# Conditioned block with scan, Fourier and gated branches, split-fp32 matmuls

A Trainium2 kernel in raw Bass, and a series of changes to it. Each change is traced through the code, then its result is given.

SP streams weight units through the four slots of `wslot`. For each unit ACT rounds a high part into `whi`, DVE (Pool for ten early units) puts the residual in `wlo`, and PE multiplies both into the PSUM tensors `ac` and `ss`. The counters `w_hi`, `w_lo` and `w_used` order each unit's rounding, use and reuse, and `ac_free` hands accumulator banks back to PE. Phases 0 to 7 cover the convolution and state scan in batches of eight groups, the gated units, the Fourier mix and three merges. Phase 8 multiplies by `w_out` in four column blocks `cb`, alternating between `ac` and `ss`, while ACT sums squares into `ssq` and DVE scales by `GG` into `Og`. DVE then applies the normalisation and adds `x`, and SP stores the output in pieces counted by `o_done`.

## The inputs

The reference program's inputs, by name, type and shape:

~~~text
x: float32 [1, 512, 2048]
c: float32 [1, 2048]
ctx: float32 [1, 256, 2048]
c_ctx: float32 [2048]
w_ada: float32 [1, 2048, 6144]
b_ada: float32 [1, 6144]
g_pre: float32 [1, 2048]
g_post: float32 [1, 2048]
w_in: float32 [1, 2048, 14336]
conv_w: float32 [1, 3, 1024]
ssm_lam_re: float32 [1, 2, 64, 64]
ssm_lam_im: float32 [1, 2, 64, 64]
ssm_log_dt: float32 [1, 2, 64]
ssm_b_re: float32 [1, 2, 64, 64, 16]
ssm_b_im: float32 [1, 2, 64, 64, 16]
ssm_c_re: float32 [1, 2, 64, 16, 64]
ssm_c_im: float32 [1, 2, 64, 16, 64]
ssm_d: float32 [1, 1024]
glu_wa: float32 [1, 1024, 1024]
glu_wb: float32 [1, 1024, 1024]
fourier_w: float32 [1, 1024, 1024]
proj_a: float32 [1, 1024, 2048]
proj_b: float32 [1, 1024, 2048]
proj_c: float32 [1, 1024, 2048]
w_out: float32 [1, 2048, 2048]
~~~

## The kernel

This version passes the check below. Parts that the changes do not touch are left out, as marked.

~~~python
import math
import numpy as np
import concourse.bass as bass
from concourse import mybir
F32 = mybir.dt.float32
F32R = mybir.dt.float32r
I32 = mybir.dt.int32
ALU = mybir.AluOpType
ACT = mybir.ActivationFunctionType
D = 2048
T = 512
TC = 256
GRID = 64
W = 1024
H, P, G = 16, 64, 64
FG, FGW = 4, 256
EPS = 1e-6
KD, KW = D // 128, W // 128
TT, CT = T // 128, TC // 128
L = 8
NC, NX = TC // L, T // L
NQ = NC + NX
TU = TC + T
GB = 128 // H
NB = G // GB
PB = GB // 2
COL = dict(xa=0, ba=W, ca=2 * W, za=3 * W, u=4 * W, zb=5 * W, f=6 * W, zc=7 * W, gl=8 * W)
NSLOT = 4
TAB = 2 * (L + 1) * 2 * GB + 2 * 2 * GB * H
GC = 256
UNIT = 8
UFIRST = 8
V_BADA, V_GPRE, V_CONV, V_C, V_CC, V_END = 0, 32, 48, 72, 88, 104
class Count:
    def __init__(self, eng, sem):
        self.eng, self.sem, self.n, self.added = eng, sem, 0, 0
    def add(self, ins):
        ins.then_inc(self.sem, 1)
        self.n = self.n + 1
        self.added += 1
        return self.n
    def wait(self, n=None):
        self.eng.wait_ge(self.sem, self.n if n is None else n)
    def link(self, ins):
        self.add(ins)
        self.wait()
def repeat(eng, n, body, counts=(), peel=0, tail=0):
    starts = [c.n for c, _ in counts]
    for i in range(peel):
        body(i)
    if peel < n - tail:
        with eng.Fori(peel, n - tail) as i:
            for (c, per), s in zip(counts, starts):
                c.n = i * per + s
            body(i)
    for (c, per), s in zip(counts, starts):
        c.n = s + (n - tail) * per
    for i in range(n - tail, n):
        body(i)
def sl(i, size):
    return bass.ds(i * size, size)
def program(nc, x, c, ctx, c_ctx, w_ada, b_ada, g_pre, g_post, w_in, conv_w, lam_re, lam_im, log_dt,
# ... lines 63 to 68 left out
    top = nc.sbuf_usable_end
    def at(name, shape, off, dt=F32):
        n = int(np.prod(shape[1:])) * 4
        assert off + n <= top, (name, off, n, top)
        return nc.alloc_sbuf_tensor_at(name, shape, dt, offset=off)
    class Region:
        def __init__(self, start):
            self.p = start
        def __call__(self, name, shape, dt=F32):
            t = at(name, shape, self.p, dt)
            self.p += int(np.prod(shape[1:])) * 4
            self.p = (self.p + 31) // 32 * 32
            return t
# ... lines 82 to 113 left out
    V = r("V", [128, 2, GB, L * H])
# ... lines 115 to 117 left out
    VT = r("VT", [128, 2, GB, 128])
    Z = at("Z", [128, 2, 2, PB, NQ], r.p - 2 * GB * 128 * 4)
    M = r("M", [128, GB, 128])
    Tl = r("Tl", [16, GB, 15 * H])
    U = r("U", [128, GB, NQ])
    S = r("S", [128, 2, 2, PB, NQ])
    PH = r("PH", [128, 2, 2, PB, NQ])
    X = r("X", [128, 2, PB, 2, NX])
    B2 = r("B2", [128, 2, GB, H])
    C2 = r("C2", [128, 2, GB, H])
    yo_at = r.p
    yo = r("yo", [128, T])
    xas = r("xas", [128, T])
    cv = r("cv", [128, T])
    cy = r("cy", [128, T])
    sg = r("sg", [128, T])
    yt = r("yt", [NX, GB * 128])
    Elo_at = r.p
    Elo = r("Elo", [128, 2, 64, 16])
    Ehi = r("Ehi", [128, 2, 64, NQ // 16])
    dd = r("dd", [H, GB, H])
    hch = at("hch", [128, KD, TC], abr_at, F32R)
    drow = at("drow", [G, L, H], abr_at)
    junk = at("junk", [128, D], abr_at + KD // 2 * TC * 4)
    last4 = (KD - 4) * T * 4
    ring = [at(f"ring{n}", [128, 2, 2, 512], off)
# ... lines 144 to 150 left out
    ZN = r("ZN", [128, 7, 2, P])
# ... lines 152 to 195 left out
    ones = r("ones", [128, 128])
    pp = at("pp", [128, 2, TT, FGW], r.p)
    gwt = r("gwt", [128, 4, GC])
    gacc = r("gacc", [128, GC])
    xr = at("xr", [128, TT, D], hx_at)
    Og = at("Og", [128, TT, D], hxl_at)
    r = Region(abr_at)
    GG = r("GG", [128, D])
    gpart = r("gpart", [128, D])
    grow = r("grow", [1, D])
    baro = r("baro", [1, D])
    gate_dram = nc.dram_tensor("gate_dram", (128, D), F32, kind="Internal").ap()
    tab_dram = nc.dram_tensor("tab_dram", (128, NB * TAB), F32, kind="Internal").ap()
    fw_dram = nc.dram_tensor("fw_dram", (W, W), F32, kind="Internal").ap()
    u_dram = nc.dram_tensor("u_dram", (128, NB * TU), F32, kind="Internal").ap()
    y_dram = nc.dram_tensor("y_dram", (128, NB * T), F32, kind="Internal").ap()
    ss = nc.alloc_psum_tensor("ss", [128, 4, 512], F32)
    ac = nc.alloc_psum_tensor("ac", [128, 4, 512], F32)
    sem = nc.alloc_semaphore
    ada_in, u_out, gw_in = ([sem(f"{name}{i}") for i in range(n)]
                            for name, n in (("ada_in", 4), ("u_out", 4), ("gw_in", 4)))
# ... lines 217 to 229 left out
        sem, "m_in x_done y_ps sig_done bc2 fw_out um_ps uc_free".split())
    zeroed, y128_ps, mix_done, tab_out, tab_in, u_in, yt_cp, yb_ps, yb_cp, y_out, y_in = map(
        sem, "zeroed y128_ps mix_done tab_out tab_in u_in yt_cp yb_ps yb_cp y_out y_in".split())
    ht_done, hh_done, w_hi, w_lo, hit_done, hl_done, hs_done, b2_done, ba_done = map(
        sem, "ht_done hh_done w_hi w_lo hit_done hl_done hs_done b2_done ba_done".split())
    ml_done, o_free, gate_used, gate_out, a_done, m_done, ge_in, ge_th, gl_sig = map(
        sem, "ml_done o_free gate_used gate_out a_done m_done ge_in ge_th gl_sig".split())
    gl_done, pw_done, p_cp, p_ps, dft_in, zc_sig, gb_ps, gg_done, gp_in = map(
        sem, "gl_done pw_done p_cp p_ps dft_in zc_sig gb_ps gg_done gp_in".split())
    sq_done, o_done, xr_in, out_s, gpr_ps = map(
        sem, "sq_done o_done xr_in out_s gpr_ps".split())
    win = lambda col, n: [(w_in, 0, col, n), (w_in, 1024, col, n)]
    ph_u = (2, lambda i: [q for j in range(2) for q in win(COL["u"] + 512, (i, 2, j))])
    ph_conv = (NB, lambda i: [q for k in ("xa", "ca", "ba", "za") for q in win(COL[k], (i, 1, 0))])
    def ph_merge(branch, mat):
        return (KD // 4, lambda i: [q for j in range(4) for q in
                                    win(COL["gl"] + branch * D, (i, 4, j)) + [(mat, 0, 0, (i, 4, j))]])
    ph_glu = (KW // 4, lambda i: [q for j in range(4) for q in win(COL["zb"], (i, 4, j))
                                  + [(glu_wa, 0, 0, (i, 4, j)), (glu_wb, 0, 0, (i, 4, j))]])
    ph_f = (KW // 4, lambda i: [q for j in range(4) for q in win(COL["f"], (i, 4, j))])
# ... lines 250 to 253 left out
    ACCS = (4, 4, 8, 12, 8, 4, 8, 8)
# ... lines 255 to 257 left out
    MIX = FG
    def freed(eng, k, i, a):
        eng.wait_ge(ac_free[a % 4], i * (ACCS[k] // 4) + ((A0[k] + a) // 4 + 1
                                                         + (MIX if k >= 6 and a % 4 < 2 else 0)))
    def unit(k, i, j):
        per = len(stream[k][1](0)) if k < 8 else 8
        return i * per + (U0[k] + j), (U0[k] + j) % NSLOT, \
            i * (per * 16 // NSLOT) + ((U0[k] + j) // NSLOT + 1) * 16
# ... lines 266 to 268 left out
    def _(sp):
# ... lines 270 to 277 left out
        def first_unit(u):
            if u >= NSLOT:
                sp.wait_ge(w_used, u - (NSLOT - 1))
            sp.dma_start(wslot[:, u % NSLOT, :].rearrange("p (k c) -> p k c", k=2),
                         w_in[u * 256:(u + 1) * 256, COL["u"]:COL["u"] + 512]
                         .rearrange("(k p) c -> p k c", p=128)).then_inc(w_in_s[u % NSLOT], 16)
        for t in range(TT):
            sp.dma_start(xn[:, t, :], x[0, t * 128:(t + 1) * 128, :]).then_inc(x_in[t], 16)
# ... lines 286 to 331 left out
        def tab_load(b):
            if not isinstance(b, int):
                sp.compute_val(b * (TAB * 4))
            if not isinstance(b, int) or b:
                sp.wait_ge(cp_done, b)
            sp.dma_start(tab[:, :], tab_dram[:, bass.ds(b * TAB, TAB)]).then_inc(tab_in, 16)
# ... lines 338 to 346 left out
        def y_store(b):
            if not isinstance(b, int):
                sp.compute_val(b * (T * 4))
            sp.wait_ge(yb_cp, b + 1)
            sp.dma_start(y_dram[:, bass.ds(b * T, T)], yo[:, :]).then_inc(y_out, 16)
# ... lines 352 to 381 left out
        for k, (turns, units) in list(enumerate(stream))[1:]:
            per = len(units(0))
            def body(i):
                for j, (mat, row, col, (ii, m, jj)) in enumerate(units(i)):
# ... lines 386 to 393 left out
                    sp.dma_start(wslot[:, s, :].rearrange("p (k c) -> p k c", k=UNIT),
                                 mat[row:row + 1024, bass.ds(cc, 128)]
                                 .rearrange("(k p) c -> p k c", p=128)).then_inc(w_in_s[s], 16)
                    if k == 1 and j % 2 == 0 and j < 6 and isinstance(i, int) and i == 0:
                        u_store(5 + j // 2)
# ... lines 399 to 407 left out
                    if k == 5 and j == 2 and isinstance(i, int):
                        sp.wait_ge(gate_used, D // GC * KD)
                        sp.dma_start(gate_dram[:, D - GC:D], gacc[:, :]).then_inc(gate_out, 16)
                    if k in (2, 4) and j % 3 == 2:
# ... lines 412 to 419 left out
            if k == 5:
                sp.wait_ge(fw_out, 32 * FG)
                sp.wait_ge(w_used, U0[5])
                sp.dma_start(dftw[:, :, :], dft_w.rearrange("(k p) c -> p k c", p=128)).then_inc(dft_in, 16)
                sp.dma_start(dftt[:, :, :, :], dft_t.rearrange("a (k p) c -> p a k c", p=128)).then_inc(dft_in, 16)
        for cb in range(4):
            for j in range(8):
                u = U0[-1] + cb * 8 + j
                sp.wait_ge(w_used, u - (NSLOT - 1))
                sp.dma_start(wslot[:, u % NSLOT, :].rearrange("p (k c) -> p k c", k=2),
                             w_out[j * 256:(j + 1) * 256, cb * 512:(cb + 1) * 512]
                             .rearrange("(k p) c -> p k c", p=128)).then_inc(w_in_s[u % NSLOT], 16)
                if cb == 0 and j == 3:
                    sp.wait_ge(w_used, U0[-1])
                    sp.wait_ge(gate_out, 16 * (D // GC))
                    sp.dma_start(grow[0:1, :], g_post[0:1, :]).then_inc(gp_in, 16)
                    sp.dma_start(baro[0:1, :], b_ada[0:1, 2 * D:3 * D]).then_inc(gp_in, 16)
                    sp.dma_start(gpart[:, :], gate_dram[:, :]).then_inc(gp_in, 16)
            if cb == 1:
                for t in range(TT):
                    sp.dma_start(xr[:, t, :], x[0, t * 128:(t + 1) * 128, :]).then_inc(xr_in, 16)
        for n in range(2 * TT):
            t, w = n // 2, slice(n % 2 * D // 2, (n % 2 + 1) * D // 2)
            sp.wait_ge(o_done, n + 1)
            sp.dma_start(out[0, t * 128:(t + 1) * 128, w], Og[:, t, w]).then_inc(out_s, 16)
        sp.wait_ge(out_s, 16 * 2 * TT)
    @blk.gpsimd
    def _(pool):
        st = Count(pool, pool_s)
        g = nc.gpsimd
        st.link(g.memset(ident[:, :], 0.0))
        g.affine_select(out=ident[:, :], in_=ident[:, :], compare_op=ALU.not_equal, fill=1.0, base=0,
                        pattern=[[-1, 128]], channel_multiplier=1).then_inc(id_done, 1)
        def lo(k, i, j):
            u, s, _ = unit(k, i, j)
            pool.wait_ge(w_hi, u + 1)
            g.tensor_tensor(wlo[:, s, :], wslot[:, s, :], whi[:, (U0[k] + j) % 2, :].bitcast(F32), ALU.subtract)\
                .then_inc(w_lo, 1)
        pool.wait_ge(w_lo, UFIRST)
        for j in range(10):
            lo(0, 0, j)
    @blk.tensor
    def _(pe):
# ... lines 463 to 465 left out
        tr(ss[:, 0, 0:V_END], vrow[:, :], ident[0:V_END, 0:V_END])
        tr(ss[:, 1, 0:G], drow[:, :, :].rearrange("n l h -> n (l h)"), ident[0:G, 0:G]).then_inc(vec_ps, 1)
        pe.wait_ge(cs_done, 1)
        def ada(n):
# ... lines 470 to 501 left out
        def w_of(buf, u, r, m):
            return buf[:, (r % 2) * 512 + m * 128:(r % 2) * 512 + (m + 1) * 128]
        def x_piece(q, r, ms):
            k, u = 4 * q + r, 2 * q + r // 2
            pe.wait_ge(h_done, 6 * q + r + 1)
            pe.wait_ge(w_hi, u + 1)
            for m in ms:
                w = w_of(whi[:, u % 2, :], u, r, m)
# ... lines 510 to 582 left out
        def product(k, i, j, nu, a, rhs, mid=None):
# ... lines 584 to 587 left out
            for v in range(nu):
                u, s, arrived = unit(k, i, j + v)
                h = (U0[k] + j + v) % 2
                pe.wait_ge(w_hi, u + 1)
                for q in range(UNIT):
                    w = whi[:, h, q * 128:(q + 1) * 128]
                    xh, xl = rhs(v * UNIT + q)
                    mm(ac[:, bank, :], w, xh, start=(v == 0 and q == 0), stop=False)
                    mm(ac[:, bank, :], w, xl, start=False, stop=False)
                pe.wait_ge(w_lo, u + 1)
                for q in range(UNIT):
                    last = mm(ac[:, bank, :], wlo[:, s, q * 128:(q + 1) * 128], rhs(v * UNIT + q)[0],
# ... lines 600 to 603 left out
        def u_turn(i):
            for j in range(2):
                for a in (2 * j, 2 * j + 1):
                    pe.wait_ge(ac_free[a], i + 1)
                for v in range(2):
                    u, s, _ = unit(0, i, 2 * j + v)
                    pe.wait_ge(w_hi, u + 1)
                    for q in range(UNIT):
                        n = v * UNIT + q
# ... lines 613 to 617 left out
                        mm(ac[:, 2 * j + 1, 0:TC], w, hcl[:, n, :], start=False, stop=False)
                    pe.wait_ge(w_lo, u + 1)
                    for q in range(UNIT):
                        n = v * UNIT + q
# ... lines 622 to 625 left out
                    last.then_inc(w_used, 1)
                    if i == 0 and v == 0:
                        (p0_b, p0_c)[j]()
        for i in range(2):
            u_turn(i)
        def y_back(b):
            pe.wait_ge(yt_cp, 1)
            pe.wait_ge(yt_cp, b)
            for l in range(L):
                last = tr(ss[:, 3, l * NX:(l + 1) * NX],
                          yt[:, l * 128:(l + 1) * 128], ident[0:NX, 0:NX])
            last.then_inc(yb_ps, 1)
        def conv_turn(b):
            first = isinstance(b, int) and b == 0
            product(1, b, 0, 2, 0, xs_of, mid=None if first else (lambda: y_back(b)))
            pe.wait_ge(v_done, b + 1)
            for d in range(2):
                if d and not first:
                    pe.wait_ge(yb_cp, b)
                for g in range(GB):
                    last = tr(ss[:, 2 * d + g // 4, (g % 4) * 128:(g % 4 + 1) * 128], V[:, d, g, :], ident[:, :])
                last.then_inc(vt_ps, 1)
            product(1, b, 2, 2, 1, xs_of)
            pe.wait_ge(u_in, b * (16 * L) + 16 * L)
            for d in range(2):
                pe.wait_ge(vt_cp, 2 * b + 1 + d)
                for g in range(GB):
                    last = mm(ss[:, 2 * d + g // 4, (g % 4) * NQ:(g % 4 + 1) * NQ], VT[:, d, g, :], U[:, g, :],
                              start=True, stop=True)
                last.then_inc(s_ps, 1)
            product(1, b, 4, 2, 2, xs_of)
            pe.wait_ge(s_cp, 2 * b + 2)
            pe.wait_ge(cp_done, b + 1)
            for n in range(4):
                for dq in range(4):
                    d, g = dq // 2, 4 * (dq % 2) + n
                    at0 = (L - 1) * H if d == 0 else 0
                    cp0 = 0 if d == 0 else H
                    last = mm(ss[32 * dq:32 * dq + H, 0, n * 128:(n + 1) * 128],
                              V[:, d, g, at0:at0 + H], Cp[:, d, g, cp0:cp0 + L * H], start=True, stop=True)
            last.then_inc(k_ps, 1)
            product(1, b, 6, 2, 3, xs_of)
            pe.wait_ge(t_add, b + 1)
            pe.wait_ge(x_done, b + 1)
            pe.wait_ge(m_in, b * 128 + 128)
            for g in range(GB):
                o = ss[0:NX, g // 4, (g % 4) * 128:(g % 4 + 1) * 128]
                mm(o, U[:, g, NC:NQ], M[:, g, :], start=True, stop=False)
                mm(o, X[:, 0, g // 2, g % 2, :], Cp[:, 0, g, H:(L + 1) * H], start=False, stop=False)
                last = mm(o, X[:, 1, g // 2, g % 2, :], Cp[:, 1, g, 0:L * H], start=False, stop=True)
            last.then_inc(y_ps, 1)
        repeat(pe, NB, conv_turn, peel=1)
        y_back(NB)
        def merge(k, ready):
            def body(i):
                for j in range(4):
                    product(k, i, 3 * j, 2, 2 * j, xs_of)
                    if j == 0:
                        pe.wait_ge(*ready)
                    product(k, i, 3 * j + 2, 1, 2 * j + 1, ba_of)
            repeat(pe, KD // 4, body)
# ... lines 687 to 696 left out
        def f_turn(i):
            for j in range(4):
                product(5, i, 2 * j, 2, j, xs_of)
# ... lines 700 to 728 left out
        def fw_turn(i):
            for j in range(4):
                product(6, i, 3 * j, 2, 2 * j, xs_of)
                if j == 0:
                    pe.wait_ge(mix_done, 1)
                product(6, i, 3 * j + 2, 1, 2 * j + 1, b2_of)
        repeat(pe, KW // 4, fw_turn)
        merge(7, (ba_done, 2 * KW))
        for cb in range(4):
            acc = (ac, ss)[cb % 2]
            if cb == 1:
                pe.wait_ge(gg_done, 2)
            for j in range(8):
                u, s, _ = unit(8, cb, j)
                pe.wait_ge(w_hi, u + 1)
                pe.wait_ge(w_lo, u + 1)
                if cb == 0:
                    pe.wait_ge(ml_done, 2 * j + 2)
                for t in range(TT):
                    if j == 0 and cb == 0:
                        pe.wait_ge(ac_free[t], A0[8] // 4 + (MIX if t < 2 else 0))
                    if j == 0 and cb > 1:
                        pe.wait_ge(o_free, 4 * (cb - 2) + t + 1)
                    for q in range(2):
                        kk = 2 * j + q
                        mh, ml = (m[:, kk, t * 128:(t + 1) * 128] for m in (mhi, mlo))
                        wh, wl = whi[:, u % 2, q * 512:(q + 1) * 512], wlo[:, s, q * 512:(q + 1) * 512]
                        mm(acc[:, t, :], mh, wh, start=(kk == 0), stop=False)
                        mm(acc[:, t, :], mh, wl, start=False, stop=False)
                        last = mm(acc[:, t, :], ml, wh, start=False, stop=(kk == KD - 1))
                    if j == 7 and t < 3:
                        last.then_inc(ac_done, 1)
                last.then_inc(w_used, 1)
                if cb == 0 and j == 5:
                    pe.wait_ge(gp_in, 48)
                    for q in range(4):
                        mm(ss[:, q, :], ones[:, :], gpart[:, q * 512:(q + 1) * 512], start=True, stop=False)
                        last = mm(ss[:, q, :], ones[0:1, :], baro[0:1, q * 512:(q + 1) * 512], start=False, stop=True)
                    last.then_inc(gb_ps, 1)
                if cb == 0 and j == 6:
                    pe.wait_ge(gg_done, 1)
                    for q in range(4):
                        last = mm(ss[:, q, :], ones[0:1, :], grow[0:1, q * 512:(q + 1) * 512], start=True, stop=True)
                    last.then_inc(gpr_ps, 1)
    @blk.scalar
    def _(act):
        st = Count(act, act_s)
        a = nc.scalar.activation
        cp = lambda o, i, scale=1.0: nc.scalar.activation(o, i, ACT.Copy, scale=scale)
        for rr, src in ((V_C, c[0:1, :]), (V_CC, c_ctx.rearrange("(a n) -> a n", a=1)), (V_BADA, b_ada[0:1, 0:2 * D]),
                        (V_GPRE, g_pre[0:1, :]), (V_CONV, conv_w)):
            n = src.shape[0] * src.shape[1] // 128
            act.dma_start(vrow[rr:rr + n, :], src.rearrange("a (r p) -> (a r) p", p=128)).then_inc(vec_in, 16)
# ... lines 782 to 786 left out
        act.wait_ge(vec_cp, 1)
        a(small[:, 0:32], vecs[:, V_C:V_END], ACT.Sigmoid).then_inc(sg_done, 1)
        toks = [xn[:, t, :] for t in range(TT)] + [cn[:, t, :] for t in range(CT)]
        def rows_cp(q):
            act.wait_ge(ada_used, 8 * q + 8)
            cp(rows[:, :], ss[:, 2, :]).then_inc(row_cp, 1)
        def high(q, n):
            act.wait_ge(ht_done, 6 * q + n + 1)
            o = hxh[:, 4 * q + n, :] if n < 4 else \
                hch[:, 4 * q + 2 * n - 8:4 * q + 2 * n - 6, :].rearrange("p k t -> p (k t)")
            cp(o, htmp[:, n % 3, :]).then_inc(hh_done, 1)
        def hi_first(u):
            if u >= 2:
                act.wait_ge(w_used, u - 1)
            act.wait_ge(w_in_s[u % NSLOT], 16 * (u // NSLOT + 1))
            cp(whi[:, u % 2, :], wslot[:, u % NSLOT, :]).then_inc(w_hi, 1)
        def hi(k, i, j):
            u, s, arrived = unit(k, i, j)
            act.wait_ge(w_used, u - 1)
            act.wait_ge(w_in_s[s], arrived)
            cp(whi[:, (U0[k] + j) % 2, :], wslot[:, s, :]).then_inc(w_hi, 1)
        for t in range(TT):
            act.wait_ge(x_in[t], 16)
            st.link(a(junk[:, :], toks[t], ACT.Square, accum_out=small[:, 32 + t:33 + t]))
        act.wait_ge(var_done, 1)
        a(small[:, 46:50], small[:, 40:44], ACT.Sqrt).then_inc(rt_done, 1)
        act.wait_ge(rs_done, 1)
        for t in range(TT):
            cp(toks[t], toks[t], small[:, 52 + t:53 + t]).then_inc(y_done, 1)
        rows_cp(0)
        act.wait_ge(zn_done, 1)
# ... lines 818 to 823 left out
        for t in range(TT, TT + CT):
            st.link(a(junk[:, :], toks[t], ACT.Square, accum_out=small[:, 32 + t:33 + t]))
        act.wait_ge(var_done, 2)
        a(small[:, 50:52], small[:, 44:46], ACT.Sqrt).then_inc(rt_done, 1)
        act.wait_ge(rs_done, 2)
        for t in range(TT, TT + CT):
            cp(toks[t], toks[t], small[:, 52 + t:53 + t]).then_inc(y_done, 1)
        high(0, 4)
        rows_cp(1)
# ... lines 833 to 845 left out
        for m in range(4):
            act.wait_ge(um_ps, m + 1)
            cp(u_of(m)[:, :, NC:NQ], places(ac[:, m, :])).then_inc(ac_free[m], 1)
        hi(0, 0, 0)
        hi(0, 0, 1)
        for m in range(4):
            cp(u_of(m)[:, :, 0:NC], places(ss[:, m // 2, (m % 2) * TC:(m % 2 + 1) * TC])).then_inc(uc_free, 1)
        def raw_b():
            act.wait_ge(p0_ps, 2)
# ... lines 855 to 858 left out
        def swapped_b():
            act.wait_ge(p0_cp, 2)
            cp(Brw2[0:64, :, :], B1[64:128, :, :], -1.0)
            cp(Brw2[64:128, :, :], B1[0:64, :, :]).then_inc(brw_done, 1)
# ... lines 863 to 872 left out
        for n in range(4):
# ... lines 874 to 882 left out
            if n == 1:
                raw_c(range(H // 2, H))
            act.wait_ge(w_used, U0[0] + 2 * n + 2)
            act.wait_ge(u_out[n], 16)
            cp(u_of(n)[:, :, 0:NC], places(ac[:, 2 * j + 1, 0:TC])).then_inc(ac_free[2 * j + 1], 1)
            act.wait_ge(ac_free[2 * j + 1], i + 2)
            cp(u_of(n)[:, :, NC:NQ], places(ac[:, 2 * j, :])).then_inc(ac_free[2 * j], 1)
        def turned_tables(b):
            act.wait_ge(tab_in, b * 16 + 16)
            if not (isinstance(b, int) and b == 0):
                act.wait_ge(v_done, b)
                act.wait_ge(cp_done, b)
            for T2, T1, sign in ((B2, tB1, -1.0), (C2, tC1, 1.0)):
                s1, s2 = T1[64:128], T1[0:64]
                cp(T2[0:64].rearrange("p d g h -> p (d g) h"), s1, sign)
                last = cp(T2[64:128].rearrange("p d g h -> p (d g) h"), s2, 1.0 if sign < 0 else -1.0)
            last.then_inc(bc2, 1)
        def y_cols(b):
            act.wait_ge(y_ps, b)
            cp(yt[:, :].rearrange("c (l g h) -> c g l h", g=GB, l=L),
               ss[0:NX, 0:2, :].rearrange("c q (g l h) -> c (q g) l h", l=L, h=H)).then_inc(yt_cp, 1)
        def y_rows(b):
            act.wait_ge(yb_ps, b)
            if not (isinstance(b, int) and b == 1):
                act.wait_ge(y_out, b * 16 - 16)
            cp(yo[:, :], ss[:, 3, :]).then_inc(yb_cp, 1)
        def conv_turn(b):
            first = isinstance(b, int) and b == 0
            if not first:
                y_cols(b)
            hi(1, b, 2)
            if not first:
                y_rows(b)
            hi(1, b, 3)
            act.wait_ge(w_used, b * 8 + (U0[1] + 2))
            if first:
                for m in range(4):
                    act.wait_ge(u_out[m], 32)
            cp(xas[:, :], ac[:, 0, :]).then_inc(ac_free[0], 1)
            if not first:
                act.wait_ge(x_done, b)
            for d in range(2):
                act.wait_ge(vt_ps, 2 * b + (d + 1))
                for q in range(2):
                    last = cp(VT[:, d, 4 * q:4 * q + 4, :], ss[:, 2 * d + q, :].rearrange("p (g c) -> p g c", g=4))
                last.then_inc(vt_cp, 1)
            hi(1, b, 4)
            hi(1, b, 5)
            for d in range(2):
                act.wait_ge(s_ps, 2 * b + (d + 1))
                for ri in range(2):
                    for s in range(2):
                        src = ss[64 * ri:64 * ri + 64, 2 * d:2 * d + 2, 0:4 * NQ].rearrange(
                            "p q (l s c) -> p q l s c", l=2, s=2)[:, :, :, s, :]
                        dst = S[64 * s:64 * s + 64, ri, d, :, :].rearrange("p (q l) c -> p q l c", q=2)
                        if d == 0:
                            last = cp(dst, src)
                        else:
                            cp(dst[:, :, :, 0:NC], src[:, :, :, NC - 1::-1])
                            last = cp(dst[:, :, :, NC:NQ], src[:, :, :, NQ - 1:NC - 1:-1])
                last.then_inc(s_cp, 1)
            hi(1, b, 6)
            hi(1, b, 7)
            act.wait_ge(k_ps, b + 1)
            if not first:
                act.wait_ge(m_in, b * 128)
            for q in range(2):
                back = ss[64 + 32 * q:64 + 32 * q + H, 0, :].rearrange("p (g c) -> p g c", g=4)
                forth = ss[32 * q:32 * q + H, 0, :].rearrange("p (g c) -> p g c", g=4)
                cp(Tl[:, 4 * q:4 * q + 4, 0:128], back)
                last = cp(Tl[:, 4 * q:4 * q + 4, 128:240], forth[:, :, H:128])
            last.then_inc(t_cp, 1)
            act.wait_ge(t_add, b + 1)
            if not first:
                act.wait_ge(y_ps, b)
            for j in range(L):
                act.dma_start(M[H * j:H * j + H, :, :], Tl[:, :, (L - 1 - j) * H:(L - 1 - j) * H + 128])\
                   .then_inc(m_in, 16)
            if not (isinstance(b, int) and b == NB - 1):
                turned_tables(b + 1)
            hi(1, b, 8)
            hi(1, b, 9)
            act.wait_ge(w_used, b * 8 + (U0[1] + 8))
            if not first:
                act.wait_ge(a_done, b)
            a(sg[:, :], ac[:, 3, :], ACT.Sigmoid).then_inc(sig_done, 1)
# ... lines 969 to 979 left out
        def merge(k):
            def body(i):
                for j in range(4):
                    hi(k, i, 3 * j + 2)
                    hi(k, i, 3 * j + 3)
                    act.wait_ge(w_used, i * 12 + (U0[k] + 3 * j + 2))
                    if j:
                        freed(act, k, i, 2 * j - 1)
                    elif not isinstance(i, int) or i:
                        freed(act, k, i - 1, 7)
                    a(gsig[:, :], ac[:, (2 * j) % 4, :], ACT.Sigmoid).then_inc(ac_free[(2 * j) % 4], 1)
                    hi(k, i, 3 * j + 4)
                    if k == 2 and j % 2:
                        act.wait_ge(ge_in, i * 2 + (j + 1) // 2)
                        a(gtm1[:, :], gtm1[:, :], ACT.Tanh, scale=math.sqrt(2.0 / math.pi)).then_inc(ge_th, 1)
            repeat(act, KD // 4, body, peel=1)
        merge(2)
        def glu_turn(i):
            for j in range(4):
                hi(3, i, 4 * j + 2)
                hi(3, i, 4 * j + 3)
                act.wait_ge(w_used, i * 16 + (U0[3] + 4 * j + 2))
                if j or not isinstance(i, int) or i:
                    act.wait_ge(gl_done, i * 4 + j)
                a(gsig[:, :], ac[:, (3 * j) % 4, :], ACT.Sigmoid).then_inc(gl_sig, 1)
                hi(3, i, 4 * j + 4)
                hi(3, i, 4 * j + 5)
                act.wait_ge(w_used, i * 16 + (U0[3] + 4 * j + 4))
                a(gtm1[:, :], ac[:, (3 * j + 2) % 4, :], ACT.Sigmoid).then_inc(ac_free[(3 * j + 2) % 4], 1)
        freed(act, 2, 3, 7)
# ... lines 1010 to 1013 left out
        def f_turn(i):
            for j in range(4):
                hi(5, i, 2 * j + 2)
                hi(5, i, 2 * j + 3)
                act.wait_ge(w_used, i * 8 + (U0[5] + 2 * j + 2))
                cp(fT[:, bass.ds(i * (4 * T) + j * T, T)], ac[:, j, :]).then_inc(ac_free[j], 1)
        repeat(act, KW // 4, f_turn)
# ... lines 1021 to 1023 left out
        for gr in range(FG + 1):
            if gr < FG:
# ... lines 1026 to 1030 left out
                cp(pp[:, gr % 2, :, 129:FGW], half[:, :, 129:FGW])
                cp(p128[:, :, 32 * gr:32 * gr + 1], half[:, :, 128:129]).then_inc(p_cp, 1)
            if gr:
                act.wait_ge(pw_done, 2 * gr - 1)
                act.wait_ge(ac_free[1], A0[6] // 4 + gr - 1)
                cp(gsig[:, :], ac[:, 0, :]).then_inc(ac_free[0], 1)
        def fw_turn(i):
            for j in range(4):
                hi(6, i, 3 * j + 2)
                hi(6, i, 3 * j + 3)
                act.wait_ge(w_used, i * 12 + (U0[6] + 3 * j + 2))
                if j:
                    freed(act, 6, i, 2 * j - 2)
                elif not isinstance(i, int) or i:
                    freed(act, 6, i - 1, 6)
                a(gsig[:, :], ac[:, (2 * j) % 4, :], ACT.Sigmoid).then_inc(zc_sig, 1)
                hi(6, i, 3 * j + 4)
        act.wait_ge(ac_free[1], A0[6] // 4 + MIX)
        repeat(act, KW // 4, fw_turn, peel=1)
        freed(act, 6, 1, 6)
        merge(7)
        for cb in range(4):
            for j in range(2, 10):
                if cb * 8 + j < 32:
                    hi(8, cb, j)
            if cb == 0:
                act.wait_ge(ml_done, KD)
            for t in range(TT):
                if t < 3:
                    act.wait_ge(ac_done, 3 * cb + t + 1)
                else:
                    act.wait_ge(w_used, U0[-1] + 8 * cb + 8)
                if cb or t:
                    act.wait_ge(sq_done, 4 * cb + t)
                a(gtm2[:, :], (ac, ss)[cb % 2][:, t, :], ACT.Square, accum_out=ssq[:, 4 * t + cb:4 * t + cb + 1])\
                    .then_inc(sq_done, 1)
        act.wait_ge(var_done, 3)
        a(small[:, 46:50], small[:, 40:44], ACT.Sqrt).then_inc(rt_done, 1)
    @blk.vector
    def _(dve):
        st = Count(dve, dve_s)
        v = nc.vector
        tt, ts_, stt, cpy = v.tensor_tensor, v.tensor_scalar, v.scalar_tensor_tensor, v.tensor_copy
        link = st.link
        v.memset(ss[:, 2, :], 0.0)
        st.link(v.memset(small[:, :], 0.0))
        dve.wait_ge(vec_ps, 1)
        cpy(dtab[:, :], ss[:, 1, 0:G])
        cpy(vecs[:, :], ss[:, 0, 0:V_END]).then_inc(vec_cp, 1)
        dve.wait_ge(vec_cp, 1)
        halves = ident[:, :].rearrange("p (kk h c) -> p kk h c", kk=2, h=2)
# ... lines 1082 to 1084 left out
        tt(cs[:, :, :].rearrange("p k two -> p two k"), vecs[:, V_C:V_END].rearrange("p (two k) -> p two k", two=2),
           small[:, 0:32].rearrange("p (two k) -> p two k", two=2), ALU.mult).then_inc(cs_done, 1)
        MAGIC = 1.5 * 2.0 ** 23
        def nearest(o, i, scale):
            link(ts_(o, i, scale, MAGIC, ALU.mult, ALU.add))
            link(ts_(o, o, MAGIC, None, ALU.subtract))
# ... lines 1091 to 1108 left out
        exp(a6, a0, a1, a2, a3, a4, ei[:, :])
        def rsqrt(at, n, rt):
            dve.wait_ge(rt_done, rt)
            s40, s46, s52 = (small[:, c0 + at:c0 + at + n] for c0 in (40, 46, 52))
            link(v.reciprocal(s52, s46))
# ... lines 1114 to 1116 left out
            return tt(s52, s52, s46, ALU.mult)
        def token_scale(at, n, turn):
            dve.wait_ge(act_s, at + n)
            ts_(small[:, 40 + at:40 + at + n], small[:, 32 + at:32 + at + n], 1.0 / D, EPS, ALU.mult, ALU.add)\
                .then_inc(var_done, 1)
            dve.wait_ge(var_done, turn)
            rsqrt(at, n, turn).then_inc(rs_done, 1)
        token_scale(0, TT, 1)
        link(ts_(a0, lim, a7[:, 0:1], None, ALU.mult))
# ... lines 1126 to 1207 left out
        def lo_first(u):
            dve.wait_ge(w_hi, u + 1)
            tt(wlo[:, u % NSLOT, :], wslot[:, u % NSLOT, :], whi[:, u % 2, :].bitcast(F32), ALU.subtract)\
                .then_inc(w_lo, 1)
# ... lines 1212 to 1284 left out
        def lo(k, i, j):
            u, s, _ = unit(k, i, j)
            dve.wait_ge(w_hi, u + 1)
            tt(wlo[:, s, :], wslot[:, s, :], whi[:, (U0[k] + j) % 2, :].bitcast(F32), ALU.subtract)\
                .then_inc(w_lo, 1)
# ... lines 1290 to 1335 left out
        def conv_turn(b):
# ... lines 1337 to 1396 left out
            P_, S_ = (lambda ri: g3(PH[:, ri])[:, :, w]), (lambda ri: g3(S[:, ri])[:, :, w])
# ... lines 1398 to 1456 left out
        def split(hi, lo, src=gt[:, :]):
            link(cpy(hi, src))
            return tt(lo, src, hi.bitcast(F32), ALU.subtract)
# ... lines 1460 to 1474 left out
        def merge(k, br):
            def body(i):
                for j in range(4):
                    o = mT[:, bass.ds(i * (4 * T) + j * T, T)]
                    lo(k, i, 3 * j + 2)
                    if br < 2:
                        for r in (0, 1):
                            gate_tile(br, i, 4 * j + r)
                    lo(k, i, 3 * j + 3)
                    if br < 2:
                        for r in (2, 3):
                            gate_tile(br, i, 4 * j + r)
                    freed(dve, k, i, 2 * j)
                    dve.wait_ge(w_used, i * 12 + (U0[k] + 3 * j + 3))
                    free = ac_free[(2 * j + 1) % 4]
                    if br and (j or not isinstance(i, int) or i):
                        dve.wait_ge(m_done, i * 4 + (16 * (br - 1) + j))
                    tt(o if br == 0 else gtm2[:, :], ac[:, (2 * j + 1) % 4, :], gsig[:, :], ALU.mult)\
                        .then_inc(free, 1)
                    lo(k, i, 3 * j + 4)
                    if br == 0 and j % 2:
                        gelu_in(i * 2 + j // 2)
                        gelu_out(i * 2 + j // 2)
                    if br:
                        freed(dve, k, i, 2 * j + 1)
                        tt(o if br == 1 else gt[:, :], o, gtm2[:, :], ALU.add).then_inc(m_done, 1)
                    if br == 2:
                        dve.wait_ge(m_done, i * 4 + (16 + j + 1))
                        n = bass.ds(i * 4 + j, 1)
                        split(mhi[:, n, :].rearrange("p a t -> p (a t)"),
                              mlo[:, n, :].rearrange("p a t -> p (a t)")).then_inc(ml_done, 1)
            repeat(dve, KD // 4, body, [(st, (10, 0, 4)[br])], peel=(1 if br < 2 else 0))
# ... lines 1507 to 1509 left out
        def glu_turn(i):
            for j in range(4):
# ... lines 1512 to 1514 left out
                dve.wait_ge(gl_sig, i * 4 + (j + 1))
                tt(gtm2[:, :], ac[:, za, :], gsig[:, :], ALU.mult).then_inc(ac_free[za], 1)
                lo(3, i, 4 * j + 4)
                lo(3, i, 4 * j + 5)
                dve.wait_ge(w_used, i * 16 + (U0[3] + 4 * j + 4))
                freed(dve, 3, i, 3 * j + 2)
                tt(gtm1[:, :], ac[:, wa, :], gtm1[:, :], ALU.mult).then_inc(ac_free[wa], 1)
                freed(dve, 3, i, 3 * j)
                freed(dve, 3, i, 3 * j + 1)
                tt(gt[:, :], gtm1[:, :], gtm2[:, :], ALU.mult).then_inc(gl_done, 1)
                dve.wait_ge(gl_done, i * 4 + (j + 1))
                n = bass.ds(i * 4 + j, 1)
# ... lines 1527 to 1530 left out
        def f_turn(i):
            for j in range(2, 10):
                lo(5, i, j)
# ... lines 1534 to 1539 left out
        for gr in range(FG):
            dve.wait_ge(ac_free[0], A0[6] // 4 + gr + 1)
            dve.wait_ge(pw_done, 2 * gr + 2)
            link(tt(gt[:, :], ac[:, 1, :], gsig[:, :], ALU.add))
            tt(gtm2[:, :], gsig[:, :], ac[:, 1, :], ALU.subtract).then_inc(ac_free[1], 1)
            split(b2nd[:, 2 * gr, 0, :], b2nd[:, 2 * gr, 1, :])
            dve.wait_ge(ac_free[1], A0[6] // 4 + gr + 1)
# ... lines 1547 to 1554 left out
        def fw_turn(i):
            for j in range(4):
# ... lines 1557 to 1559 left out
                dve.wait_ge(zc_sig, i * 4 + (j + 1))
                tt(gtm2[:, :], ac[:, zc, :], gsig[:, :], ALU.mult).then_inc(ac_free[zc], 1)
                freed(dve, 6, i, 2 * j)
                dve.wait_ge(w_used, i * 12 + (U0[6] + 3 * j + 3))
                tt(gt[:, :], ac[:, fw, :], gtm2[:, :], ALU.mult).then_inc(ac_free[fw], 1)
                lo(6, i, 3 * j + 4)
                freed(dve, 6, i, 2 * j + 1)
                n = bass.ds(i * 4 + j, 1)
                split(bah[:, n, :].rearrange("p a t -> p (a t)"),
                      bal[:, n, :].rearrange("p a t -> p (a t)")).then_inc(ba_done, 1)
        repeat(dve, KW // 4, fw_turn, [(st, 4)])
        merge(7, 2)
        flat = ss[:, :, :].rearrange("p q c -> p (q c)")
        for j in range(2, 8):
            lo(8, 0, j)
        dve.wait_ge(gb_ps, 1)
        cpy(GG[:, :], flat).then_inc(gg_done, 1)
        dve.wait_ge(gg_done, 1)
        lo(8, 0, 8)
        dve.wait_ge(gpr_ps, 1)
        tt(GG[:, :], GG[:, :], flat, ALU.mult).then_inc(gg_done, 1)
        dve.wait_ge(gg_done, 2)
        for cb in range(4):
            for j in range(2 if cb else 9, 10 if cb < 3 else 8):
                lo(8, cb, j)
            for t in range(TT):
                dve.wait_ge(sq_done, 4 * cb + t + 1)
                w = slice(cb * 512, cb * 512 + 512)
                tt(Og[:, t, w], (ac, ss)[cb % 2][:, t, :], GG[:, w], ALU.mult).then_inc(o_free, 1)
        link(v.tensor_reduce(small[:, 40:44], ssq[:, :].rearrange("p (t c) -> p t c", t=TT),
                             mybir.AxisListType.X, ALU.add))
        ts_(small[:, 40:44], small[:, 40:44], 1.0 / D, EPS, ALU.mult, ALU.add).then_inc(var_done, 1)
        dve.wait_ge(var_done, 3)
        link(rsqrt(0, TT, 3))
        dve.wait_ge(o_free, 4 * TT)
        dve.wait_ge(xr_in, 64)
        for t in range(TT):
            for h in range(2):
                o = Og[:, t, h * D // 2:(h + 1) * D // 2]
                stt(o, o, small[:, 52 + t:53 + t], xr[:, t, h * D // 2:(h + 1) * D // 2], ALU.mult, ALU.add)\
                    .then_inc(o_done, 1)
    block.__exit__(None, None, None)
CONV_STEPS = 12
TAB_STORES = 4
NAMES = ['x', 'c', 'ctx', 'c_ctx', 'w_ada', 'b_ada', 'g_pre', 'g_post', 'w_in', 'conv_w', 'ssm_lam_re',
         'ssm_lam_im', 'ssm_log_dt', 'ssm_b_re', 'ssm_b_im', 'ssm_c_re', 'ssm_c_im', 'ssm_d', 'glu_wa', 'glu_wb',
         'fourier_w', 'proj_a', 'proj_b', 'proj_c', 'w_out']
def fourier_tables():
    k = np.arange(FGW)
    w = 2 * np.pi * (np.outer(k, k) % FGW) / FGW
# ... lines 1610 to 1614 left out
def kernel(**inputs):
# ... lines 1616 to 1623 left out
    for name, a in arrays.items():
        args.append(nc.dram_tensor(name, a.shape, mybir.dt.from_np(a.dtype), kind="ExternalInput").ap())
    args.append(nc.dram_tensor("out", (1, T, D), F32, kind="ExternalOutput").ap())
# ... lines 1627 to 1630 left out
~~~

## The check

Each version is built for the chip and then run in the instruction-level simulator with its race detector on. The run must end, and the outputs must be finite and agree with the reference within bounds. A version can fail by a data race (a PSUM bank conflict among them), a semaphore race, a deadlock, NaN or inf, wrong values, a read of memory that it has not written, or a refusal by the build. The simulator fills memory that was never written with NaN and refuses most reads of bytes that still belong to an earlier tile.

## Change 1, to the kernel above

~~~diff
--- before.py
+++ after.py
@@ -202,8 +202,8 @@
     r = Region(abr_at)
     GG = r("GG", [128, D])
     gpart = r("gpart", [128, D])
-    grow = r("grow", [1, D])
-    baro = r("baro", [1, D])
+    gall = r("gall", [128, D])
+    ball = r("ball", [128, D])
     gate_dram = nc.dram_tensor("gate_dram", (128, D), F32, kind="Internal").ap()
     tab_dram = nc.dram_tensor("tab_dram", (128, NB * TAB), F32, kind="Internal").ap()
     fw_dram = nc.dram_tensor("fw_dram", (W, W), F32, kind="Internal").ap()
@@ -236,8 +236,8 @@
         sem, "ml_done o_free gate_used gate_out a_done m_done ge_in ge_th gl_sig".split())
     gl_done, pw_done, p_cp, p_ps, dft_in, zc_sig, gb_ps, gg_done, gp_in = map(
         sem, "gl_done pw_done p_cp p_ps dft_in zc_sig gb_ps gg_done gp_in".split())
-    sq_done, o_done, xr_in, out_s, gpr_ps = map(
-        sem, "sq_done o_done xr_in out_s gpr_ps".split())
+    sq_done, o_done, xr_in, out_s, all_in = map(
+        sem, "sq_done o_done xr_in out_s all_in".split())
     win = lambda col, n: [(w_in, 0, col, n), (w_in, 1024, col, n)]
     ph_u = (2, lambda i: [q for j in range(2) for q in win(COL["u"] + 512, (i, 2, j))])
     ph_conv = (NB, lambda i: [q for k in ("xa", "ca", "ba", "za") for q in win(COL[k], (i, 1, 0))])
@@ -432,9 +432,9 @@
                 if cb == 0 and j == 3:
                     sp.wait_ge(w_used, U0[-1])
                     sp.wait_ge(gate_out, 16 * (D // GC))
-                    sp.dma_start(grow[0:1, :], g_post[0:1, :]).then_inc(gp_in, 16)
-                    sp.dma_start(baro[0:1, :], b_ada[0:1, 2 * D:3 * D]).then_inc(gp_in, 16)
                     sp.dma_start(gpart[:, :], gate_dram[:, :]).then_inc(gp_in, 16)
+                    sp.dma_start(ball[:, :], b_ada[0:1, 2 * D:3 * D].to_broadcast([128, D])).then_inc(all_in, 16)
+                    sp.dma_start(gall[:, :], g_post[0:1, :].to_broadcast([128, D])).then_inc(all_in, 16)
             if cb == 1:
                 for t in range(TT):
                     sp.dma_start(xr[:, t, :], x[0, t * 128:(t + 1) * 128, :]).then_inc(xr_in, 16)
@@ -737,7 +737,7 @@
         for cb in range(4):
             acc = (ac, ss)[cb % 2]
             if cb == 1:
-                pe.wait_ge(gg_done, 2)
+                pe.wait_ge(gg_done, 1)
             for j in range(8):
                 u, s, _ = unit(8, cb, j)
                 pe.wait_ge(w_hi, u + 1)
@@ -760,16 +760,10 @@
                         last.then_inc(ac_done, 1)
                 last.then_inc(w_used, 1)
                 if cb == 0 and j == 5:
-                    pe.wait_ge(gp_in, 48)
+                    pe.wait_ge(gp_in, 16)
                     for q in range(4):
-                        mm(ss[:, q, :], ones[:, :], gpart[:, q * 512:(q + 1) * 512], start=True, stop=False)
-                        last = mm(ss[:, q, :], ones[0:1, :], baro[0:1, q * 512:(q + 1) * 512], start=False, stop=True)
+                        last = mm(ss[:, q, :], ones[:, :], gpart[:, q * 512:(q + 1) * 512], start=True, stop=True)
                     last.then_inc(gb_ps, 1)
-                if cb == 0 and j == 6:
-                    pe.wait_ge(gg_done, 1)
-                    for q in range(4):
-                        last = mm(ss[:, q, :], ones[0:1, :], grow[0:1, q * 512:(q + 1) * 512], start=True, stop=True)
-                    last.then_inc(gpr_ps, 1)
     @blk.scalar
     def _(act):
         st = Count(act, act_s)
@@ -1573,11 +1567,11 @@
         for j in range(2, 8):
             lo(8, 0, j)
         dve.wait_ge(gb_ps, 1)
-        cpy(GG[:, :], flat).then_inc(gg_done, 1)
+        dve.wait_ge(all_in, 32)
+        tt(GG[:, :], ball[:, :], flat, ALU.add).then_inc(gg_done, 1)
+        lo(8, 0, 8)
         dve.wait_ge(gg_done, 1)
-        lo(8, 0, 8)
-        dve.wait_ge(gpr_ps, 1)
-        tt(GG[:, :], GG[:, :], flat, ALU.mult).then_inc(gg_done, 1)
+        tt(GG[:, :], GG[:, :], gall[:, :], ALU.mult).then_inc(gg_done, 1)
         dve.wait_ge(gg_done, 2)
         for cb in range(4):
             for j in range(2 if cb else 9, 10 if cb < 3 else 8):
~~~

The change replaces the one-row loads and ones-matmuls for `g_post` and `b_ada` with broadcast DMAs into `gall` and `ball`, and lowers the PE wait at `cb == 1`. Two things are to be checked: whether the add that first raises `gg_done` is the last read of `flat` before PE rewrites `ss`, and whether all 128 partitions under `gall` and `ball` are free when SP loads them.

`flat` is a view of all four banks of `ss`. DVE now reads it once, in `tt(GG[:, :], ball[:, :], flat, ALU.add).then_inc(gg_done, 1)`; the later multiply takes `GG` and `gall`. During `cb` 0 PE accumulates in `ac` and writes `ss` only at `j == 5`, raising `gb_ps`. Its next write to `ss` is in `cb` 1, behind `pe.wait_ge(gg_done, 1)`. The increment rides on the add and fires at its completion, so the read is over by then.

`at` counts `np.prod(shape[1:])`, so `grow` and `baro` already took 8192 bytes each and `gall` and `ball` keep those offsets. Partition 0 of these bytes is loaded at this same line in the passing kernel. SP first waits for `w_used` at `U0[-1]`, so PE has finished phases 0 to 7, and ACT and DVE have rounded and subtracted the last unit of phase 7. What they still run of that phase works on `gsig`, `gtm2`, `gt`, `mT`, `mhi` and `mlo` at full height, so partition 0 stands for the rest.

The two loads bring `all_in` to 32, the count DVE awaits before reading either. `gp_in` carries one load and PE awaits 16.

Verdict: it passes the check.

Result: the version passed the check.

## Change 2, on top of change 1

~~~diff
--- before.py
+++ after.py
@@ -1573,8 +1573,8 @@
         dve.wait_ge(gg_done, 1)
         tt(GG[:, :], GG[:, :], gall[:, :], ALU.mult).then_inc(gg_done, 1)
         dve.wait_ge(gg_done, 2)
-        for cb in range(4):
-            for j in range(2 if cb else 9, 10 if cb < 3 else 8):
+        for cb in range(3):
+            for j in range(2 if cb else 9, 10):
                 lo(8, cb, j)
             for t in range(TT):
                 dve.wait_ge(sq_done, 4 * cb + t + 1)
~~~

The change shortens the last DVE loop over `cb` to three passes, each running `lo` up to `j` = 9. Two things are to be checked: whether `w_lo` still reaches every count that PE waits for in `cb` 3, and whether `o_free` reaches `4 * TT` with columns 1536 to 2047 of `Og` written before the final `stt`.

The last `lo` call of `merge(7, 2)` is `lo(k, i, 3 * j + 4)` at `i` 3, `j` 3, leaving `w_lo` at `U0[-1] + 2`. The calls for `cb` 0 bring it to `U0[-1] + 10`, and passes 1 and 2 add eight each, giving `U0[-1] + 26`. PE at `cb` 3, `j` 2 waits for `u + 1`, which is `U0[-1] + 27`. The six `lo` calls that would follow are gone, so PE stops there.

ACT's Squares of `cb` 3 fill `ssq` columns 3, 7, 11 and 15. The first waits for `ac_done` 10, which PE raises at `j == 7` of `cb` 3, so `sq_done` stays at 12. DVE needs only 12 now and goes straight to `v.tensor_reduce(small[:, 40:44], ssq[:, :]...`, which takes all sixteen columns. Four of them were never written.

`o_free` ends at 12 while `dve.wait_ge(o_free, 4 * TT)` asks for 16, and `Og` columns 1536 to 2047 stay unwritten. That hang is a second fault, but the reduce stands ahead of that wait on DVE and is met first.

Verdict: it reads memory that it has not written, or goes out of bounds.

Result: the version read memory that it had not written, or went out of bounds.

~~~text
RuntimeError: Attempt to read data for sbuf tensor ssq_143 (id: 100) accessed memory that's potentially conflicting with
  - Elo_87 (line 73, 
~~~

## Change 3, on top of change 1

~~~diff
--- before.py
+++ after.py
@@ -737,7 +737,7 @@
         for cb in range(4):
             acc = (ac, ss)[cb % 2]
             if cb == 1:
-                pe.wait_ge(gg_done, 1)
+                pe.wait_ge(gg_done, 2)
             for j in range(8):
                 u, s, _ = unit(8, cb, j)
                 pe.wait_ge(w_hi, u + 1)
~~~

The change raises the count of `gg_done` that PE awaits before `cb` 1 from 1 to 2. Two things are to be checked: whether DVE can raise `gg_done` to 2, passing `lo(8, 0, 8)` on the way, without any PE work from `cb` 1, and whether every read of `ss` through `flat` is complete at that count.

The second increment of `gg_done` is on `tt(GG[:, :], GG[:, :], gall[:, :], ALU.mult)`, which DVE issues after `lo(8, 0, 8)`. That call needs `w_hi` at `U0[-1] + 9`, from ACT's `hi(8, 0, 8)`. ACT there waits for `w_used` at `U0[-1] + 7`, which PE's `j` 6 of `cb` 0 supplies, and for the slot's load, which SP issues at `w_used` `U0[-1] + 5`. PE's `j` 6 and 7 need `w_lo` up to `U0[-1] + 8`, given by `lo(8, 0, 6)` and `lo(8, 0, 7)` ahead of DVE's wait on `gb_ps`. `gb_ps` comes at `j == 5`, and SP issues the `all_in` loads during `cb` 0. Every link precedes PE's `cb` 1, so no circle forms.

`flat` is read by one instruction, the add that raises `gg_done` to 1. DVE waits for that count with `dve.wait_ge(gg_done, 1)` before it issues the multiply, which reads only `GG` and `gall`. At count 2 the add is complete, so PE's first write to `ss` in `cb` 1 follows the last read.

Verdict: it passes the check.

Result: the version passed the check.
